# A change to a kernel

A Trainium2 kernel in Tile. Each change is traced through the code before it is run; then its result is given, and at the end why.

## The inputs

From the reference program:

~~~python
D_MODEL = 1024
BATCH = 1
SEQ = 512
DEPTH = 1
GRID_W = 64
CTX_LEN = 256
CHUNK = 64
HG_HEADS = 8
HG_DK = 128
HG_DV = 128
HG_WIDTH = HG_HEADS * HG_DK
MA_INNER = 2 * D_MODEL
MA_HEAD_DIM = 64
MA_HEADS = MA_INNER // MA_HEAD_DIM
MA_GROUPS = 8
MA_STATE = 128
MA_CONV = 5
MA_XB = MA_INNER + MA_GROUPS * MA_STATE
MA_XBC = MA_XB + MA_GROUPS * MA_STATE
PEER_HEADS = 8
PEER_NKEYS = 128
PEER_EXPERTS = PEER_NKEYS * PEER_NKEYS
PEER_TOPK = 16
PEER_DKEY = 256
PEER_BLOCK = 128
DN_ALPHA = (2.0 * DEPTH) ** 0.25
DN_BETA = (8.0 * DEPTH) ** -0.25
LN_EPS = 1e-6
STATE_SIZES = (HG_WIDTH, HG_WIDTH, HG_WIDTH, MA_XB, MA_HEADS, MA_HEADS)
READ_SIZES = (HG_WIDTH, HG_WIDTH, MA_GROUPS * MA_STATE, MA_INNER, D_MODEL, D_MODEL)
STATE_DIM = sum(STATE_SIZES)
IN_DIM = STATE_DIM + sum(READ_SIZES)
kernel_name = 'hybrid_hgrn2_ssd_peer_dit_block'
_first_inputs = setup_inputs
_narrow_inputs = setup_inputs
~~~

The reference program's inputs, by name, type and shape:

~~~text
x: float32 [1, 512, 1024]
c: float32 [1, 1024]
ctx: float32 [1, 256, 1024]
c_ctx: float32 [1024]
w_ada: float32 [1, 1024, 6144]
b_ada: float32 [1, 6144]
w_in: float32 [1, 1024, 13376]
hg_lb_logits: float32 [2, 2, 1024]
hg_norm_w: float32 [1, 128]
ma_conv_w: float32 [1, 4096, 5]
ma_conv_b: float32 [1, 4096]
ma_dt_bias: float32 [1, 2, 32]
ma_a_log: float32 [1, 2, 32]
ma_d: float32 [1, 32]
ma_norm_w: float32 [1, 2048]
w_branch_a: float32 [1, 1024, 1024]
w_branch_b: float32 [1, 2048, 1024]
w_out: float32 [1, 1024, 1024]
ln1_g: float32 [1, 1024]
ln1_b: float32 [1, 1024]
peer_wq: float32 [1, 1024, 2048]
peer_subkeys: float32 [1, 8, 2, 128, 128]
peer_u: float32 [1, 16384, 1024]
peer_v: float32 [1, 16384, 1024]
ln2_g: float32 [1, 1024]
ln2_b: float32 [1, 1024]
~~~

## The kernel

This version passes the check below. Parts that the changes do not touch are left out, as marked.

~~~python
import itertools
import math
from contextlib import ExitStack
import numpy as np
import concourse.bass as bass
import concourse.tile as tile
from concourse import mybir
F32 = mybir.dt.float32
F32R = mybir.dt.float32r
BF = mybir.dt.bfloat16
U8 = mybir.dt.uint8
I32 = mybir.dt.int32
# ... lines 13 to 18 left out
P = 128
D = 1024
KD = 8
T = 512
TT = 4
TC = 256
TA = T + TC
HEADS = 8
GROUPS = 8
EPS = 1e-6
ALPHA = 2.0 ** 0.25
EARLY = 9
# ... lines 31 to 39 stand in the diff
    cols = []
    for h in range(HEADS):
        cols += [O_FF + h * P, O_FB + h * P, O_IV + h * P, O_Q + h * P, O_OG + h * P]
    for g in range(GROUPS):
# ... lines 44 to 47 left out
def constants():
    i = np.arange(P)
    a = i[:, None]
    b = i[None, :]
    f = np.float32
    cst = [np.eye(P), a <= b, a >= b, a > b, a < b, np.ones((P, P)), np.broadcast_to(i.astype(f)[None, :], (P, P))]
    return np.ascontiguousarray(np.concatenate([np.asarray(x).astype(f) for x in cst], 1))
C_ID, C_LE, C_GE, C_GT, C_LT, C_ONE, C_IOTA = range(7)
class K:
# ... lines 57 to 59 left out
    def pool(self, name, bufs=1, space=None):
# ... lines 61 to 65 left out
    def setup(self):
        nc, a = self.nc, self.a
        self.cp = self.pool("consts")
        self.st = nc.gpsimd
        self.wp = self.pool("weights")
        self.dram = self.pool("dram", space=DRAM)
        self.pp_cm = self.tc.tile_pool(name="psum", bufs=1, space=PSUM)
        self.pp = self.pp_cm.__enter__()
        cst = self.cp.tile([P, 7, P], F32, name="cst")
# ... lines 75 to 78 left out
        self.ones_r = self.cp.tile([P, P], F32R, name="ones_r")
        nc.vector.tensor_copy(self.ones_r, self.ones)
        self.eps = self.cp.tile([P, 1], F32, name="eps")
# ... lines 82 to 84 left out
    def split(self, hi, lo, src):
        nc = self.nc
        return (nc.scalar.activation(hi, src, AF.Copy),
                nc.vector.tensor_tensor(lo, src, hi.bitcast(F32), op=ALU.subtract))
    def weights(self, src):
        return self.weights_split(*self.weights_load(src))
    def weights_load(self, src):
        w = self.wp.tile([P, KD, P], F32, name="w_raw", bufs=3)
        return w, self.nc.sync.dma_start(w, src)
    def weights_split(self, w, ld):
        wh = self.wp.tile([P, KD, P], F32R, name="w_hi", bufs=2)
        wl = self.wp.tile([P, KD, P], F32R, name="w_lo", bufs=2)
        self.w_ins = (ld,) + self.split(wh, wl, w)
        return wh, wl
    def mm3(self, ps, wts, xh, xl, sl, first=True, last=True, ks=range(KD)):
        nc = self.nc
        wh, wl = wts
        for k in ks:
            h, l = (xh[k][:, sl], xl[k][:, sl]) if isinstance(xh, list) else (xh[:, k, sl], xl[:, k, sl])
            nc.tensor.matmul(ps, lhsT=wh[:, k], rhs=h, start=first and k == ks[0], stop=False)
            nc.tensor.matmul(ps, lhsT=wh[:, k], rhs=l, start=False, stop=False)
            nc.tensor.matmul(ps, lhsT=wl[:, k], rhs=h, start=False, stop=last and k == ks[-1])
    def ada_setup(self):
        nc, a, cp = self.nc, self.a, self.cp
        cc = cp.tile([P, 2, KD], F32, name="cc")
        nc.sync.dma_start(cc, a["cc"])
        nc.scalar.activation(cc, cc, AF.Silu)
        self.cl = cp.tile([P, KD, 32], F32, name="cl")
        for i in range(2):
            nc.vector.tensor_copy(self.cl[:, :, 16 * i:16 * i + 16], cc[:, i].unsqueeze(2).to_broadcast([P, KD, 16]))
        self.bada = cp.tile([P, 48], F32, name="bada")
# ... lines 116 to 120 left out
    def ada_cols(self, blk, row):
        nc = self.nc
        tp = self.ps().rearrange("p (a b c d) -> p a b c d", a=4, b=4, c=2)
        for q in range(4):
            nc.tensor.transpose(tp[:, q].rearrange("p a b c -> p (a b c)"), row[:, q * P:(q + 1) * P], self.ident)
        md = self.cp.tile([P, 2, 4, 4], F32, name=f"mod{blk}")
# ... lines 127 to 130 left out
    def ada_rest(self):
        nc, a = self.nc, self.a
        for blk in (1, 2):
# ... lines 134 to 136 left out
                    w = self.wp.tile([P, D], F32, name="w_raw", bufs=3)
# ... lines 138 to 140 left out
            row = self.cp.tile([P, 512], F32, name=f"ada_row{blk}")
# ... lines 142 to 159 left out
    def ps(self, tag="wk", bufs=6):
        return self.pp.tile([P, 512], F32, name=tag, bufs=bufs)
# ... lines 162 to 167 left out
        for sl in (slice(0, T), slice(T, TA))[:2 if with_ctx else 1]:
            pt = self.ps("mm", 2)[:, :sl.stop - sl.start]
            self.mm3(pt, wts, self.uh, self.ul, sl)
            yield pt
    def tmp(self):
        return self.tpool.tile([P, T], F32, name="tmp", bufs=7)
    def silu_ps(self, dst, ps, n=T):
# ... lines 175 to 177 left out
        nc.scalar.activation(h, ps, AF.Copy, scale=0.5)
        nc.scalar.activation(t, ps, AF.Tanh, scale=0.5)
# ... lines 180 to 192 left out
        nc.scalar.activation(r, ps, AF.Ln, bias=self.eps, scale=1.0 / n)
        nc.scalar.activation(r, r, AF.Exp, scale=-0.5)
        return r
    def hgrn(self):
        nc, a = self.nc, self.a
        with self.tc.tile_pool(name="o", bufs=1, side="right", reuse_waits="tile") as op:
# ... lines 199 to 210 left out
                pa = self.ps("mm", 2)
# ... lines 212 to 215 left out
    def hgrn_heads(self):
        nc, a = self.nc, self.a
        with self.tc.tile_pool(name="hg", bufs=1, reuse_waits="tile") as hp:
# ... lines 219 to 231 left out
            nc.scalar.activation(e, e, AF.Exp)
# ... lines 233 to 239 left out
            cur, before = {}, iter(())
            for _ in self.hgrn_inputs(hp, 0, fm, fa, cur):
                pass
            for h in range(HEADS):
                nxt = {}
                scan = self.hgrn_scan(hp, h, mask, hw, cur)
                if h + 1 < HEADS:
                    plan = zip(HPLAN, self.hgrn_inputs(hp, h + 1, fm, fa, nxt))
                else:
                    self.dt_proj()
                    plan = zip(HLAST, self.gate_b)
                for steps, _ in plan:
                    for c in steps:
                        next(before if c == "b" else scan, None)
                cur, before = nxt, scan
            for _ in before:
                pass
    def hgrn_inputs(self, hp, h, fm, fa, res):
        nc = self.nc
        V, A = nc.vector, nc.scalar
        mul = ALU.mult
        F = hp.tile([P, 2, TA], F32, name="hg_F", bufs=2)
        Kk = hp.tile([P, 2, TA], F32, name="hg_K", bufs=2)
        for d in range(2):
            for n, p in enumerate(self.proj(5 * h + d, True)):
                A.activation(F[:, d, :TC] if n else F[:, d, TC:], p, AF.Tanh, scale=0.5)
                if n == 0:
                    yield
            V.tensor_scalar(F[:, d], F[:, d], fm[:, d, h:h + 1], fa[:, d, h:h + 1], op0=mul, op1=ALU.add)
            V.tensor_scalar(Kk[:, d], F[:, d], -1.0, 1.0, op0=mul, op1=ALU.add)
            yield
        vT = hp.tile([P, TA], F32, name="hg_vT")
        for n, p in enumerate(self.proj(5 * h + 2, True)):
            A.activation(vT[:, :TC] if n else vT[:, TC:], p, AF.Copy)
            if n == 0:
                yield
        v = hp.tile([P, 6, P], F32, name="hg_v", bufs=2)
        for i0, n in ((0, 2), (2, 4)):
# ... lines 278 to 280 left out
            A.activation(v[:, i0:i0 + n], tp[:, :n], AF.Copy)
        yield
# ... lines 283 to 289 left out
    def hgrn_scan(self, hp, h, mask, hw, inputs):
        nc = self.nc
        V, A = nc.vector, nc.scalar
        mul = ALU.mult
# ... lines 294 to 301 left out
        ps = self.ps().rearrange("p (a b) -> p a b", b=P)
# ... lines 303 to 308 left out
        cur, off = F, 0
        for lv in range(9):
# ... lines 311 to 356 left out
            cur, off = nxt, off + nb // 2
# ... lines 358 to 366 left out
        sp = self.ps().rearrange("p (a b) -> p a b", b=P)
# ... lines 368 to 379 left out
        yield
        pr = next(sums)
        r = self.rstd_ps(pr, P)
        o = self.tmp()
        V.tensor_tensor(o, po, r, op=mul)
        V.scalar_tensor_tensor(o, o, hw, sog, op0=mul, op1=mul)
        self.split(self.oh[h], self.ol[h], o)
    def dt_proj(self):
# ... lines 388 to 390 left out
        w = self.wp.tile([P, KD, 64], F32, name="w_raw", bufs=3)
        nc.sync.dma_start(w, a["w_dt"])
        wh = self.wp.tile([P, KD, 64], F32R, name="w_hi", bufs=2)
        wl = self.wp.tile([P, KD, 64], F32R, name="w_lo", bufs=2)
        self.split(wh, wl, w)
        pt, pc = self.ps("mm", 2)[:64], self.ps("mm", 2)[:64, :TC]
        self.mm3(pt, (wh, wl), self.uh, self.ul, slice(0, T))
        self.mm3(pc, (wh, wl), self.uh, self.ul, slice(T, TA))
# ... lines 399 to 402 left out
    def dt_stage(self):
        nc, a = self.nc, self.a
        V, A = nc.vector, nc.scalar
        mul, add = ALU.mult, ALU.add
        sc = self.tpool.tile
        self.wgt = sc([P, 6, 64], F32, name="wgt")
        self.est = sc([P, 5, 2, 32], F32, name="est")
        self.b_scr = self.dram.tile([2, 64, T], F32R, name="b_scr")
        self.l_hl = [sc([64, T], F32R, name=f"l_hl{i}") for i in range(2)]
        with self.tc.tile_pool(name="dt", bufs=1, reuse_waits="tile") as dp:
            col, x = self.dt_col, self.dt_x
            ea = dp.tile([64, 1], F32, name="dt_a")
            A.activation(ea, col[:, 1:2], AF.Exp)
            def t_(nm, dt=F32):
                return dp.tile([64, TA], dt, name="dt_" + nm)
            e, s, y, dt, dA = t_("e"), t_("s"), t_("y"), t_("dt"), t_("dA")
            A.activation(e, x, AF.Abs)
            A.activation(e, e, AF.Exp, scale=-1.0)
# ... lines 421 to 436 left out
            V.copy_predicated(lnd, small, x)
            dtt = dp.tile([P, 6, 64], F32, name="dt_tok")
            dAt = [dp.tile([P, 6, 64], F32, name=f"dA_tok{d}") for d in range(2)]
            for src in (dt, dA):
# ... lines 441 to 443 left out
                if src is dt:
                    A.activation(dtt, tp, AF.Copy)
                else:
                    for d in range(2):
                        V.memset(dAt[d], 0.0)
                        A.activation(dAt[d].rearrange("p c (g d h) -> p (c g) d h", d=2, h=4)[:, :, d],
                                     tp.rearrange("p c (g d h) -> p (c g) d h", d=2, h=4)[:, :, d], AF.Copy)
# ... lines 451 to 455 left out
            A.activation(l.rearrange("p (c t) -> p c t", t=P), lp, AF.Copy)
            self.split(self.l_hl[0], self.l_hl[1], l)
            bias = s[:, :T]
            V.tensor_tensor(bias, lnd[:, TC:], l, op=ALU.subtract)
            b_hl = [dp.tile([64, T], F32R, name=f"b_hl{i}") for i in range(2)]
            self.split(b_hl[0], b_hl[1], bias)
            for i in range(2):
                self.dma_r(self.b_scr[i], b_hl[i])
            wp_ = self.ps()[:, :384].rearrange("p (c n) -> p c n", n=64)
            for c in range(6):
                for d in range(2):
                    nc.tensor.matmul(wp_[:, c], lhsT=self.cst[:, (C_GT, C_LT)[d]], rhs=dAt[d][:, c], start=d == 0, stop=d == 1)
            A.activation(self.wgt, wp_, AF.Exp)
            V.tensor_tensor(self.wgt, self.wgt, dtt, op=mul)
            tp = self.ps()[:, :384]
            for d in range(2):
                nc.tensor.matmul(tp, lhsT=self.ones, rhs=dAt[d].rearrange("p c n -> p (c n)"), start=d == 0, stop=d == 1)
            tp = tp.rearrange("p (c g d h) -> p c g d h", c=6, g=8, d=2)
            A.activation(self.est[:, :, 0].rearrange("p c (g h) -> p c g h", h=4), tp[:, :5, :, 0], AF.Exp)
            for st, c in enumerate((1, 0, 5, 4, 3)):
                A.activation(self.est[:, st, 1].rearrange("p (g h) -> p g h", h=4), tp[:, c, :, 1], AF.Exp)
            self.dump("dt", dt)
            self.dump("wgt", self.wgt)
    def ssd(self):
        nc, a = self.nc, self.a
        V = nc.vector
        with self.tc.tile_pool(name="ssd", bufs=1, reuse_waits="tile") as sp:
            cw = sp.tile([P, 32, 6], F32, name="cw")
            nc.sync.dma_start(cw, a["conv"])
            V.tensor_scalar(cw, cw, 0.5, None, op0=ALU.mult)
            nw = sp.tile([P, 2, 16], F32, name="ma_nw")
            nc.sync.dma_start(nw, a["ma_cols"])
            LH = [sp.tile([24, 8, P], F32R, name=f"LH{i}") for i in range(2)]
            RH = [sp.tile([24, T], F32R, name=f"RH{i}") for i in range(2)]
            ES = sp.tile([24, 4, P], F32R, name="ES")
            for q in range(4):
                st = self.tmp()[:24]
                nc.sync.dma_start(st, a["ssd_sel"][:, q * T:(q + 1) * T])
                if q < 2:
                    dst = [LH[i][:, 4 * q:4 * q + 4].rearrange("p a b -> p (a b)") for i in range(2)]
                else:
# ... lines 497 to 506 stand in the diff
                V.memset(pads[i], 0.0)
                V.memset(padc[i], 0.0)
            self.yz = self.dram.tile([16, P, T], F32, name="yz_scr")
            cnt = [0]
            def conv(idx, ch, dst, with_ctx):
# ... lines 512 to 514 left out
                for n, p in enumerate(self.proj(idx, with_ctx)):
                    tok = n == 0
                    if tok:
                        nc.scalar.activation(pd[:, :, 2:10].rearrange("p w r -> p r w"),
                                             p.rearrange("p (r w) -> p r w", r=8), AF.Copy)
                    else:
                        nc.scalar.activation(pcx[:, 2:2 + TC], p, AF.Copy)
# ... lines 522 to 525 left out
                    ac = part(self.tmp())
# ... lines 527 to 529 left out
                    th = part(self.tmp())
                    nc.scalar.activation(th, ac, AF.Tanh)
                    V.scalar_tensor_tensor(part(dst[:, -T:] if tok else dst), th, 1.0, ac, op0=ALU.add, op1=ALU.mult)
                    yield
            gates = itertools.chain(self.gates_a(), self.gate_b)
            cur, before = {}, iter(())
            for _ in self.ssd_inputs(sp, 0, conv, cur):
# ... lines 537 to 543 stand in the diff
                    plan = zip(LAST, gates)
                for steps, _ in plan:
                    for c in steps:
                        next(before if c == "b" else scan, None)
                cur, before = nxt, scan
            for _ in before:
                pass
        self.yz_cm = self.tc.tile_pool(name="yz", bufs=1, side="right", reuse_waits="tile")
        yzp = self.yz_cm.__enter__()
        self.yzt = [[yzp.tile([P, KD, T], F32R, name=f"yz{i}{j}") for j in range(2)] for i in range(2)]
        def load_yz(k):
            w = self.wp.tile([P, 2, T], F32, name="w_raw", bufs=3)
            nc.sync.dma_start(w, self.yz[k:k + 2].rearrange("k p t -> p k t"))
            self.split(*(y[k // 8][:, k % 8:k % 8 + 2] for y in self.yzt), w)
        k = 0
        for _ in gates:
# ... lines 560 to 565 left out
    def gates_a(self):
        nc = self.nc
        for j in range(8):
            y = self.tmp()
            nc.sync.dma_start(y, self.ya[j])
            t = self.tmp()
            nc.scalar.activation(t, next(self.proj(88 + 2 * j, False)), AF.Tanh, scale=0.5)
            nc.vector.scalar_tensor_tensor(t, t, 1.0, y, op0=ALU.add, op1=ALU.mult)
            self.st.dma_start(self.gab[0, j], t)
            yield
    def gates_b(self):
        for j in range(8):
            t = self.tmp()
            self.nc.scalar.activation(t, next(self.proj(89 + 2 * j, False)), AF.Tanh, scale=0.5)
            self.st.dma_start(self.gab[1, j], t)
            yield
    def ssd_inputs(self, sp, g, conv, res):
        nc = self.nc
        V, A = nc.vector, nc.scalar
        mul, add = ALU.mult, ALU.add
        base = 40 + 6 * g
        xs = []
        for j in range(2):
            xs.append(sp.tile([P, TA], F32, name="xs", bufs=4))
            yield from conv(base + j, 2 * g + j, xs[j], True)
        B = sp.tile([P, TA], F32, name="Bc", bufs=2)
        yield from conv(base + 2, 16 + g, B, True)
        C = sp.tile([P, T], F32, name="Cc", bufs=2)
        z = []
        res.update(xs=xs, B=B, C=C, z=z)
        yield from conv(base + 3, 24 + g, C, False)
        for j in range(2):
            pz = next(self.proj(base + 4 + j, False))
            zz = sp.tile([P, T], F32, name="z", bufs=4)
            h, t = self.tmp(), self.tmp()
            pv = pz.rearrange("p (r w) -> p r w", r=8)
            A.activation(h.rearrange("p (w r) -> p r w", r=8), pv, AF.Copy, scale=0.5)
            A.activation(t.rearrange("p (w r) -> p r w", r=8), pv, AF.Tanh, scale=0.5)
# ... lines 604 to 610 stand in the diff
        xs, B, C, z = (inputs[k] for k in ("xs", "B", "C", "z"))
        for i in range(2):
            self.dma_r(RH[8 * i:8 * i + 8], self.l_hl[i][8 * g:8 * g + 8])
            self.dma_r(LH[16 + 4 * i:20 + 4 * i], self.b_scr[i, 8 * g:8 * g + 8].rearrange("p (c s) -> c p s", s=P))
        xt = sp.tile([P, 6, 256], F32, name="x_tok")
        for j in range(2):
            for i0, n in ((0, 2), (2, 4)):
# ... lines 618 to 620 left out
                A.activation(xt[:, i0:i0 + n, j * P:(j + 1) * P], tp[:, :n], AF.Copy)
        bt = sp.tile([P, 6, P], F32, name="B_tok")
        for i0, n in ((0, 2), (2, 4)):
# ... lines 624 to 626 left out
            A.activation(bt[:, i0:i0 + n], tp[:, :n], AF.Copy)
        yield
        xw = [sp.tile([P, 6, 256], F32, name=f"xw{d}") for d in range(2)]
        for d, c0, c1 in ((0, 0, 2), (1, 0, 2), (0, 2, 5), (1, 3, 6)):
            w = self.wgt[:, c0:c1, 8 * g + 4 * d:8 * g + 4 * d + 4].unsqueeze(3).to_broadcast([P, c1 - c0, 4, 64])
            V.tensor_tensor(xw[d][:, c0:c1].rearrange("p c (h n) -> p c h n", n=64),
                            xt[:, c0:c1].rearrange("p c (h n) -> p c h n", n=64), w, op=mul)
        hs = sp.tile([P, 5, 2, 256], F32, name="h_st")
        for st in range(5):
            ps = self.ps().rearrange("p (a b) -> p a b", b=256)
            for d, c in ((0, st), (1, (1, 0, 5, 4, 3)[st])):
                nc.tensor.matmul(ps[:, d], lhsT=bt[:, c], rhs=xw[d][:, c], start=True, stop=True)
            if st == 0:
                A.activation(hs[:, 0], ps, AF.Copy)
            else:
                w = self.est[:, st, :, 4 * g:4 * g + 4].unsqueeze(3).to_broadcast([P, 2, 4, 64])
                V.tensor_tensor(hs[:, st].rearrange("p d (h n) -> p d h n", n=64),
                                hs[:, st - 1].rearrange("p d (h n) -> p d h n", n=64), w, op=mul)
                V.tensor_tensor(hs[:, st], hs[:, st], ps, op=add)
        yield
        cbp = self.ps().rearrange("p (a b) -> p a b", b=P)
# ... lines 648 to 671 stand in the diff
        for j in range(2):
            if j:
                Ms = scores(j)
            yield
            yi = self.ps()
            for c in range(4):
                for hh in range(2):
# ... lines 679 to 684 stand in the diff
                nc.tensor.matmul(pe, lhsT=ES[:, 2 * d + j], rhs=RH, start=True, stop=True)
                E = self.tmp()
                A.activation(E, pe, AF.Exp)
                pi = self.ps()
                for c in range(4):
                    nc.tensor.matmul(pi[:, c * P:(c + 1) * P],
                                     lhsT=hs[:, 1 + (3 - c if d else c), d, j * P:(j + 1) * P],
# ... lines 692 to 697 stand in the diff
            V.scalar_tensor_tensor(y, xs[j][:, TC:], nw[:, 1, 2 * g + j:2 * g + j + 1], td[0], op0=mul, op1=add)
            if g == 0 and j == 0:
                self.dump("y0", y)
            V.tensor_tensor(z[j], y, z[j], op=mul)
            ys.append(z[j])
            yield
        sq = [self.tmp() for _ in ys]
# ... lines 705 to 708 left out
        yield
        r = self.rstd_ps(next(sums), 256)
        for j in range(2):
            i = 2 * g + j
            V.scalar_tensor_tensor(ys[j], ys[j], nw[:, 0, i:i + 1], r, op0=mul, op1=mul)
            self.st.dma_start(self.yz[i], ys[j])
            if "yz" in self.dbg:
                nc.sync.dma_start(self.dbg["yz"][i], ys[j])
    def merge(self):
        nc, a, tc = self.nc, self.a, self.tc
        V, A = nc.vector, nc.scalar
        mul, add, sub = ALU.mult, ALU.add, ALU.subtract
        self.tp_cm.__exit__(None, None, None)
        with ExitStack() as rs:
            gm = rs.enter_context(tc.tile_pool(name="gm", bufs=1, reuse_waits="tile"))
            g_t = gm.tile([P, D], F32, name="g_row")
            self.gate_row(2, g_t)
            self.g2 = self.dram.tile([P, D], F32, name="g2_scr")
# ... lines 727 to 735 left out
                    w = self.wp.tile([P, 4, 256], F32, name="w_raw", bufs=3)
# ... lines 737 to 740 left out
                pb = self.ps("mm", 2)
# ... lines 742 to 758 left out
            po = rs.enter_context(tc.tile_pool(name="post", bufs=1, side="right", reuse_waits="tile"))
            wo.append([po.tile([P, KD, 256], F32R, name=f"wo{i}") for i in range(2)])
            load_wo(3)
            row = {}
            for nm in ("ln1_g", "ln1_b"):
                row[nm] = po.tile([P, D], F32, name=nm)
                nc.sync.dma_start(row[nm], a[nm].to_broadcast([P, D]))
            self.x1 = self.dram.tile([TT, P, D], F32, name="x1_scr")
            xs, zs = [], []
            for i in range(TT):
                xs.append(po.tile([P, D], F32, name="x_in", bufs=4))
                nc.sync.dma_start(xs[i], a["x"][i * P:(i + 1) * P])
                A.activation(xs[i], xs[i], AF.Copy, scale=ALPHA)
            def out_proj(i, qs):
                for q in qs:
                    ps = self.ps("mm", 2)[:, :256]
# ... lines 775 to 778 left out
                    sl = slice(q * 256, (q + 1) * 256)
                    t = po.tile([P, 256], F32, name="g_mix", bufs=2)
                    V.tensor_tensor(t, ps, self.g1[:, sl], op=mul)
                    nc.gpsimd.tensor_tensor(xs[i][:, sl], xs[i][:, sl], t, op=add)
            self.acts = self.dram.tile([P, P, T], F32, name="act_scr")
            def tail(*tiles):
                z = [xs[i] for i in tiles]
                self.norm(po, [(x, x) for x in z], row["ln1_g"], row["ln1_b"])
                xn = [po.tile([P, D], F32, name="xn", bufs=2) for _ in z]
                self.norm(po, list(zip(z, xn)))
                for n, i in enumerate(tiles):
                    self.st.dma_start(self.x1[i], z[n])
                    if "x1" in self.dbg:
                        nc.sync.dma_start(self.dbg["x1"][i], z[n])
                    self.modulated_T(po, xn[n], self.uh, self.ul, self.sc2, self.sh2, slice(i * P, (i + 1) * P))
# ... lines 794 to 797 left out
            for i in (2, 3):
                out_proj(i, (0,))
            out_proj(2, (1, 2, 3))
            tail(0)
            out_proj(3, (1, 2, 3))
            tail(1)
            for e in range(EARLY):
                self.u_tile(e, slice(0, 256), gt()[:, :256])
            with tc.issue_after(self.n_ins[1].ins):
                tail(2, 3)
            self.dump("u2h", self.uh.bitcast(F32))
            self.dump("u2l", self.ul.bitcast(F32))
    def u_tile(self, e, sl, act):
        wts = self.weights(self.a["u"][e])
        ps = self.ps("mm", 2)[:, sl]
        self.mm3(ps, wts, self.uh, self.ul, sl)
        self.nc.scalar.activation(act, ps, AF.Gelu)
        self.st.dma_start(self.acts[e, :, sl], act)
    def route(self, pp, iT):
        nc, a = self.nc, self.a
        V, A = nc.vector, nc.scalar
        mul, add = ALU.mult, ALU.add
        sk = pp.tile([P, 16, P], F32, name="subk")
        nc.sync.dma_start(sk, a["subk"])
        s = [pp.tile([P, 16, P], F32, name=f"s{i}") for i in range(TT)]
        for n in range(16):
            wts = self.weights(a["wq"][n])
            pq = self.ps("mm", 2)
            self.mm3(pq, wts, self.uh, self.ul, slice(0, T))
            q = pp.tile([P, T], F32, name="q", bufs=2)
            A.activation(q, pq, AF.Copy)
            pc = self.ps().rearrange("p (a b) -> p a b", b=P)
            for i in range(TT):
                nc.tensor.matmul(pc[:, i], lhsT=q[:, i * P:(i + 1) * P], rhs=sk[:, n], start=True, stop=True)
            for i in range(TT):
                A.activation(s[i][:, n], pc[:, i], AF.Copy)
# ... lines 834 to 840 stand in the diff
            V.match_replace(src, val[:, :8], src, -3.0e38)
            V.max(val[:, 8:], src)
            V.max_index(idx[:, 8:], val[:, 8:], src)
        yield
        for i in range(TT):
            v = pp.tile([P, 8, 2, 16], F32, name="tk_v", bufs=2)
            ix = pp.tile([P, 8, 2, 16], U32, name="tk_i", bufs=2)
            for n in range(16):
                top16(s[i][:, n], v[:, n // 2, n % 2], ix[:, n // 2, n % 2])
                if n % 3 == 2:
                    yield
            xf = pp.tile([P, 8, 2, 16], F32, name="tk_f", bufs=2)
            V.tensor_copy(xf, ix)
            cand = big()
            V.tensor_tensor(cand.rearrange("p h (a b) -> p h a b", b=16), v[:, :, 0].unsqueeze(3).to_broadcast([P, 8, 16, 16]),
                            v[:, :, 1].unsqueeze(2).to_broadcast([P, 8, 16, 16]), op=add)
            tv = pp.tile([P, 8, 16], F32, name="tk_tv", bufs=2)
            pos = pp.tile([P, 8, 16], U32, name="tk_pos", bufs=2)
            for h in range(8):
                top16(cand[:, h], tv[:, h], pos[:, h])
                if h % 2 == 1:
                    yield
            top, tv = tv, pp.tile([P, 8, 16], F32, name="tk_e", bufs=2)
            V.tensor_tensor(tv, top, top[:, :, 0:1].to_broadcast([P, 8, 16]), op=ALU.subtract)
            A.activation(tv, tv, AF.Exp)
# ... lines 866 to 870 left out
            for j in range(2):
# ... lines 872 to 884 left out
                sel = pp.tile([P, 8, 16], F32, name="tk_sel", bufs=4)
# ... lines 886 to 905 left out
    def gates(self, gp, iT):
        nc = self.nc
        V, A = nc.vector, nc.scalar
# ... lines 909 to 911 left out
        for i in range(TT):
            stage = gp.tile([P, P, P], F32, name="stage")
            for t0 in range(0, P, 8):
# ... lines 915 to 925 left out
                for b in range(2):
# ... lines 927 to 932 left out
                    A.activation(stage[:, :, t1:t1 + 4].rearrange("p i t -> p t i"), ps, AF.Copy)
                yield
            for q in range(4):
                self.st.dma_start(self.G[i, :, 32 * q:32 * q + 32], stage[:, 32 * q:32 * q + 32])
    def peer(self):
        nc, a, tc = self.nc, self.a, self.tc
        V, A = nc.vector, nc.scalar
        self.G = self.dram.tile([TT, P, P, P], F32, name="G_scr")
        acts = self.acts
        vo = self.pool("v_ops")
        with tc.tile_pool(name="peer", bufs=1, reuse_waits="tile") as cp:
            iT = [cp.tile([P, T], BF, name=f"iT{j}") for j in range(5)]
# ... lines 945 to 951 stand in the diff
                    yield
            us = u_stage()
            with tc.tile_pool(name="route", bufs=1, reuse_waits="tile") as pp:
                rt = self.route(pp, iT)
                next(rt)
                for _ in rt:
                    next(us)
            with tc.tile_pool(name="gates", bufs=1, reuse_waits="tile") as gp:
                for n, _ in enumerate(self.gates(gp, iT)):
                    if n % 2:
                        next(us)
                for _ in us:
                    pass
        self.pp_cm.__exit__(None, None, None)
        mul, add, sub = ALU.mult, ALU.add, ALU.subtract
# ... lines 967 to 989 stand in the diff
                    n = e - P + NT
                    if n < 6:
                        vh, vl = (x.rearrange("p a b -> p (a b)")[:, n * D:(n + 1) * D].rearrange("p (a b) -> p a b", b=P)
                                  for x in (self.uh, self.ul))
                    else:
                        vh, vl = (vp.tile([P, KD, P], F32R, name=f"v_late{i}{n}") for i in range(2))
                    self.split(vh, vl, w)
                else:
                    vh, vl = self.weights(a["v"][e])
                return wh, wl, vh.rearrange("p a b -> p (a b)"), vl.rearrange("p a b -> p (a b)")
            def accum(e, i, wh, wl, vh, vl, js=(0, 1)):
                ts = slice(i * P, (i + 1) * P)
                for n, (w, v) in enumerate(((wh, vh), (wh, vl), (wl, vh))):
# ... lines 1003 to 1005 left out
            for e in range(P - NT):
                with ExitStack() as late:
                    if e < 2:
                        for ins in self.u_ins:
                            late.enter_context(tc.issue_after(ins.ins))
# ... lines 1011 to 1020 stand in the diff
                z = zs[i]
                for j in range(2):
                    for e in range(P - NT, P):
                        accum(e, i, *ops[e - P + NT], (j,))
                    sl = slice(j * 512, (j + 1) * 512)
                    t = vp.tile([P, T], F32, name="g_ffn", bufs=2)
                    V.tensor_tensor(t, acc[i][j], g2[:, sl], op=mul)
                    V.tensor_tensor(z[:, sl], z[:, sl], t, op=add)
                self.norm(vp, [(z, z)], row["ln2_g"], row["ln2_b"], 512)
                for j in range(2):
                    sl = slice(j * 512, (j + 1) * 512)
                    nc.sync.dma_start(self.out[i * P:(i + 1) * P, sl], z[:, sl])
    def norm(self, pool, xs, gain=None, shift=None, chunk=D):
        V = self.nc.vector
        mul, add = ALU.mult, ALU.add
        def col(nm, n=1):
            return [pool.tile([P, n], F32, name=nm, bufs=4) for _ in xs]
        st, mv, r, v, t, nb = col("ln_st", 12), col("ln_mv", 2), col("ln_r"), col("ln_v"), col("ln_t"), col("ln_nb")
        N = range(len(xs))
        parts = [slice(c, c + chunk) for c in range(0, D, chunk)]
# ... lines 1041 to 1087 left out
    def front(self):
        nc, a = self.nc, self.a
        V, A = nc.vector, nc.scalar
# ... lines 1091 to 1094 left out
        self.tp_cm = self.tc.tile_pool(name="tmp", bufs=1, reuse_waits="tile")
# ... lines 1096 to 1099 left out
        with self.tc.tile_pool(name="front", bufs=1, reuse_waits="tile") as fp:
            wv = a["w_ada"][:, :2 * D].rearrange("(k p) (j h c) -> h k p j c", p=P, j=2, h=2)
            xs, ws = [], [[], []]
            def load_x(src):
                xs.append(fp.tile([P, D], F32, name="x_in", bufs=6))
                nc.sync.dma_start(xs[-1], src)
            def load_ada(h):
                for k in range(KD):
                    ws[h].append(fp.tile([P, 2, 512], F32, name="ada_w", bufs=12))
# ... lines 1109 to 1132 left out
            def modulation(h):
                row = fp.tile([P, 256], F32, name="ada_row", bufs=2)
# ... lines 1135 to 1144 left out
            def modulate(h, n):
                sl = (slice(0, T), slice(T, TA))[n]
# ... lines 1147 to 1159 left out
            out = [(self.ps("mm", 2), self.ps()[:, :TC]) for _ in range(2)]
# ... lines 1161 to 1178 left out
def emit(tc, a, out, dbg=None, stop=None, skip=()):
    with ExitStack() as ctx:
        k = K(ctx, tc, a, out, dbg)
        for st in ST:
            if st not in skip:
                getattr(k, st)()
            if st == stop:
                return
def hg_masks():
    s = np.arange(P)[:, None]
    t = np.arange(P)[None, :]
    m = [((s >> (l + 1)) == (t >> (l + 1))) & ((s >> l) != (t >> l)) for l in range(7)]
    return np.ascontiguousarray(np.concatenate(m, 1).astype(np.int32))
def ssd_consts():
    sel = np.zeros((24, 2048), np.float32)
    lh = sel[:, :1024].reshape(24, 8, P)
    rh = sel[:, 1024:1536].reshape(24, 4, P)
    es = sel[:, 1536:].reshape(24, 4, P)
    for hl in range(2):
        for d in range(2):
            for h in range(4):
                row = hl * 8 + d * 4 + h
                lh[row, d * 4 + h] = 1.0
                es[row, d * 2 + h // 2, (h % 2) * 64:(h % 2) * 64 + 64] = 1.0
        for c in range(4):
# ... lines 1204 to 1211 stand in the diff
    return np.ascontiguousarray(np.stack([v[:, :, o:o + n] for o in cols]))
def c_(x):
    return np.ascontiguousarray(x)
def layout(x, c, ctx, c_ctx, w_ada, b_ada, w_in, hg_lb_logits, hg_norm_w,
           ma_conv_w, ma_conv_b, ma_dt_bias, ma_a_log, ma_d, ma_norm_w,
           w_branch_a, w_branch_b, w_out, ln1_g, ln1_b,
           peer_wq, peer_subkeys, peer_u, peer_v, ln2_g, ln2_b):
# ... lines 1219 to 1221 left out
    d["cc"] = c_(np.stack([c[0].reshape(KD, P).T, c_ctx.reshape(KD, P).T], 1))
# ... lines 1223 to 1227 left out
    d["hg_w"] = c_(hg_norm_w.reshape(P, 1))
    d["hg_mask"] = hg_masks()
    rows = np.arange(64).reshape(2, GROUPS, 4).transpose(1, 0, 2).reshape(64)
    d["w_dt"] = c_(blocks(w_in[0], [O_DT], 64)[0][:, :, rows])
# ... lines 1232 to 1238 stand in the diff
    d["w_out"] = c_(blocks(w_out[0], range(0, D, 256), 256).reshape(4, P, 2, 4, 256).transpose(0, 2, 1, 3, 4))
    d["ln1_g"], d["ln1_b"] = c_(ln1_g), c_(ln1_b)
    d["ln2_g"], d["ln2_b"] = c_(ln2_g), c_(ln2_b)
    d["wq"] = blocks(peer_wq[0], range(0, 2 * D, P))
# ... lines 1243 to 1247 left out
def kernel(**inputs):
    import concourse.bacc as bacc
    from concourse.bass_utils import run_bass_kernel_spmd
    arrays = layout(**{k: np.asarray(v) for k, v in inputs.items()})
# ... lines 1252 to 1254 left out
    out = nc.dram_tensor("out", (T, D), F32, kind="ExternalOutput").ap()
# ... lines 1256 to 1258 left out
    return r.results[0]["out"].reshape(1, T, D)
~~~

## The check

Each version is built for the chip and then run in the instruction-level simulator with its race detector on. The run must end, and the outputs must be finite and agree with the reference within bounds. A version can fail by a data race, a semaphore race, a deadlock, NaN or inf, wrong values, a read of memory that it has not written, or a refusal by the build. The simulator fills memory that was never written with NaN and refuses most reads of bytes that still belong to an earlier tile. Tile gives a tile its slot at its first write; tiles of one tag take their slots in the order in which the code first writes them, while other ready work may be reordered; a deadlock over slots is found when the kernel is built. The race detector takes semaphore waits and drains, with what follows from them, as order. Queue order serves between TensorE's matmuls and transposes, except in the row-tile case below; on another engine it does not order a compute instruction's write after an earlier compute instruction's read, whatever the distance. It also counts as data races, when nothing orders them, two engines on one PSUM bank and 32-partition quadrant, reads included; two matmuls from different row tiles of one tiling mode into one bank and quadrant; and two Pool instructions in which different Q7 cores both read or both write the same 16 partitions, the cores being counted from each operand's start partition. A wait on an engine's compute instruction covers its earlier compute instructions. Most reads of SBUF or PSUM bytes last written under another tensor's name are refused, padding included.

## Change 1, to the kernel above

~~~diff
--- before.py
+++ after.py
@@ -31,9 +31,8 @@
 NB = 1
 HPLAN = ("b", "s", "s", "ss", "s", "ss", "s", "ss")
 HLAST = ("bss", "sss", "sss", "ss")
-PLAN = ("b", "bs", "s", "", "bs", "", "s", "", "s")
+PLAN = ('b', 's', 'bs', 'bs', '', 'bs', 'bs', '', 'bs')
 LAST = ("bs", "bs", "bs", "s", "s", "s")
-NEG = -1e30
 O_FF, O_FB, O_IV, O_XH, O_B, O_DT = 0, 1024, 2048, 3072, 5120, 6144
 O_Q, O_OG, O_C, O_Z, O_GA, O_GB = 6208, 7232, 8256, 9280, 11328, 12352
 def w_in_blocks():
@@ -497,10 +496,10 @@
                     dst = RH if q == 2 else [ES.rearrange("p a b -> p (a b)")]
                 for d in dst:
                     V.tensor_copy(d, st)
-            ng = self.tmp()[:, :3 * P]
-            nc.sync.dma_start(ng, a["neg"])
-            neg = sp.tile([P, 3, P], BF, name="neg")
-            V.tensor_copy(neg.rearrange("p a b -> p (a b)"), ng)
+            ng = self.tmp()[:, :2 * P]
+            nc.sync.dma_start(ng, a["tri"])
+            tri = sp.tile([P, 2, P], BF, name="tri")
+            V.tensor_copy(tri.rearrange("p a b -> p (a b)"), ng)
             pads = [sp.tile([P, 64, 12], F32, name=f"pad{i}") for i in range(2)]
             padc = [sp.tile([P, TC + 4], F32, name=f"padc{i}") for i in range(2)]
             for i in range(2):
@@ -537,7 +536,7 @@
                 pass
             for g in range(GROUPS):
                 nxt = {}
-                scan = self.ssd_group(sp, g, cur, LH[g % 2], RH[g % 2], ES, neg, nw)
+                scan = self.ssd_group(sp, g, cur, LH[g % 2], RH[g % 2], ES, tri, nw)
                 if g + 1 < GROUPS:
                     plan = zip(PLAN, self.ssd_inputs(sp, g + 1, conv, nxt))
                 else:
@@ -604,7 +603,7 @@
             V.scalar_tensor_tensor(zz, t, 1.0, h, op0=add, op1=mul)
             z.append(zz)
             yield
-    def ssd_group(self, sp, g, inputs, LH, RH, ES, neg, nw):
+    def ssd_group(self, sp, g, inputs, LH, RH, ES, tri, nw):
         nc = self.nc
         V, A = nc.vector, nc.scalar
         mul, add = ALU.mult, ALU.add
@@ -648,24 +647,22 @@
         for c in range(4):
             nc.tensor.matmul(cbp[:, c], lhsT=B[:, TC + c * P:TC + (c + 1) * P], rhs=C[:, c * P:(c + 1) * P],
                              start=True, stop=True)
-        cb = sp.tile([P, T], F32, name="CB")
-        A.activation(cb.rearrange("p (a b) -> p a b", b=P), cbp, AF.Copy)
+        cb = [sp.tile([P, 4, P], F32, name=f"CB{d}") for d in range(2)]
+        for d in range(2):
+            V.tensor_tensor(cb[d], cbp, tri[:, d:d + 1].to_broadcast([P, 4, P]), op=mul)
         def scores(j):
             Ms = []
             for hh in range(2):
                 L = []
                 for d in range(2):
                     ps = self.ps()
-                    nc.tensor.matmul(ps, lhsT=LH[:, 4 * d + 2 * j + hh], rhs=RH, start=True, stop=False)
-                    nc.tensor.matmul(ps.rearrange("p (a b) -> p a b", b=P), lhsT=neg[:, 2],
-                                     rhs=neg[:, d:d + 1].to_broadcast([P, 4, P]), start=False, stop=True)
-                    le = sp.tile([P, T], F32, name="Lm", bufs=4)
+                    nc.tensor.matmul(ps, lhsT=LH[:, 4 * d + 2 * j + hh], rhs=RH, start=True, stop=True)
+                    le = sp.tile([P, T], F32, name="Lm", bufs=5)
                     A.activation(le, ps, AF.Exp)
+                    V.scalar_tensor_tensor(le, le, 3e38, cb[d].rearrange("p a b -> p (a b)"), op0=ALU.min, op1=mul)
                     L.append(le)
-                M = sp.tile([P, T], F32, name="Mm", bufs=2)
-                V.tensor_tensor(M, L[0], L[1], op=add)
-                V.tensor_tensor(M, M, cb, op=mul)
-                Ms.append(M)
+                V.tensor_tensor(L[0], L[0], L[1], op=add)
+                Ms.append(L[0])
             return Ms
         Ms = scores(0)
         ys = []
@@ -679,6 +676,7 @@
                     nc.tensor.matmul(yi[64 * hh:64 * hh + 64, c * P:(c + 1) * P],
                                      lhsT=xt[:, 2 + c, (2 * j + hh) * 64:(2 * j + hh) * 64 + 64],
                                      rhs=Ms[hh][:, c * P:(c + 1) * P], start=True, stop=True)
+            yield
             td = []
             for d in range(2):
                 pe = self.ps()
@@ -692,6 +690,8 @@
                                      rhs=C[:, c * P:(c + 1) * P], start=True, stop=True)
                 V.tensor_tensor(E, E, pi, op=mul)
                 td.append(E)
+                if not d:
+                    yield
             V.tensor_tensor(td[0], td[0], td[1], op=add)
             V.tensor_tensor(td[0], td[0], yi, op=add)
             y = self.tmp()
@@ -834,7 +834,7 @@
         iota = pp.tile([P, 16, 16], BF, name="iota16")
         V.tensor_copy(iota, self.cst[:, C_IOTA, :16].unsqueeze(2).to_broadcast([P, 16, 16]))
         def big():
-            return pp.tile([P, 8, 256], F32, name="big", bufs=2)
+            return pp.tile([P, 8, 256], F32, name="big")
         def top16(src, val, idx):
             V.max(val[:, :8], src)
             V.max_index(idx[:, :8], val[:, :8], src)
@@ -945,7 +945,7 @@
             def u_stage():
                 for e in range(P):
                     sl = slice(256 if e < EARLY else 0, T)
-                    act = cp.tile([P, T], F32, name="act", bufs=6)[:, sl]
+                    act = cp.tile([P, T], F32, name="act", bufs=4)[:, sl]
                     self.u_tile(e, sl, act)
                     if e == P - 5:
                         self.u_ins = self.w_ins
@@ -967,23 +967,25 @@
         NT = 8
         with tc.tile_pool(name="vst", bufs=1, reuse_waits="tile") as vp, \
                 tc.tile_pool(name="v_ps", bufs=1, space=PSUM, reuse_waits="tile") as pp:
+            zs = [vp.tile([P, D], F32, name=f"x1_{i}") for i in range(TT)]
             g2 = vp.tile([P, D], F32, name="g2")
-            nc.sync.dma_start(g2, self.g2)
-            row = {}
-            for nm in ("ln2_g", "ln2_b"):
-                row[nm] = vp.tile([P, D], F32, name=nm)
-                nc.sync.dma_start(row[nm], a[nm].to_broadcast([P, D]))
+            row = {nm: vp.tile([P, D], F32, name=nm) for nm in ("ln2_g", "ln2_b")}
             acc = [[pp.tile([P, T], F32, name=f"acc{i}{j}") for j in range(2)] for i in range(TT)]
+            def gated(e):
+                at = vo.tile([P, 2, T], F32, name="at", bufs=2)
+                nc.sync.dma_start(at, acts[e:e + 2].rearrange("e p t -> p e t"))
+                g = vo.tile([P, TT, 2, P], F32, name="g", bufs=2)
+                nc.sync.dma_start(g, self.G[:, :, e:e + 2].rearrange("i p e t -> p i e t"))
+                av = at.rearrange("p e (i t) -> p e i t", t=P)
+                V.tensor_tensor(av, av, g.rearrange("p i e t -> p e i t"), op=mul)
+                return at
             def operands(e):
                 late = e >= P - NT
-                at = vo.tile([P, T], F32, name="at", bufs=2)
-                nc.sync.dma_start(at, acts[e])
-                g = vo.tile([P, TT, P], F32, name="g", bufs=2)
-                nc.sync.dma_start(g, self.G[:, :, e].rearrange("i p t -> p i t"))
-                V.tensor_tensor(at, at, g.rearrange("p i t -> p (i t)"), op=mul)
-                wh = (vp if late else vo).tile([P, T], F32R, name="Wh_l" if late else "Wh", bufs=NT if late else 2)
-                wl = (vp if late else vo).tile([P, T], F32R, name="Wl_l" if late else "Wl", bufs=NT if late else 2)
-                self.split(wh, wl, at)
+                if e % 2 == 0:
+                    self.gated = gated(e)
+                wh, wl = ((vp if late else vo).tile([P, T], F32R, name=nm + "_l" * late, bufs=NT if late else 2)
+                          for nm in ("Wh", "Wl"))
+                self.split(wh, wl, self.gated[:, e % 2])
                 if late:
                     w = self.wp.tile([P, KD, P], F32, name="w_raw", bufs=3)
                     nc.sync.dma_start(w, a["v"][e])
@@ -1011,10 +1013,11 @@
                     op = operands(e)
                 for i in range(TT):
                     accum(e, i, *op)
+            nc.sync.dma_start(g2, self.g2)
+            for nm in row:
+                nc.sync.dma_start(row[nm], a[nm].to_broadcast([P, D]))
             ops = [operands(e) for e in range(P - NT, P)]
-            zs = []
             for i in range(TT):
-                zs.append(vp.tile([P, D], F32, name=f"x1_{i}"))
                 nc.sync.dma_start(zs[i], self.x1[i])
                 A.activation(zs[i], zs[i], AF.Copy, scale=ALPHA)
             for i in range(TT):
@@ -1204,8 +1207,8 @@
             rh[16 + hl * 4 + c, c] = 1.0
     s = np.arange(P)[:, None]
     t = np.arange(P)[None, :]
-    neg = [np.where(s <= t, 0.0, NEG), np.where(s >= t, 0.0, NEG), np.eye(P)]
-    return sel, np.ascontiguousarray(np.concatenate(neg, 1).astype(np.float32))
+    tri = [s <= t, s >= t]
+    return sel, np.ascontiguousarray(np.concatenate(tri, 1).astype(np.float32))
 def blocks(w, cols, n=P):
     k = w.shape[0] // P
     v = w.reshape(k, P, w.shape[1]).transpose(1, 0, 2)
@@ -1232,7 +1235,7 @@
     d["dt_col"] = c_(np.stack([ma_dt_bias[0].reshape(64)[rows], ma_a_log[0].reshape(64)[rows]], 1))
     d["conv"] = c_(np.concatenate([ma_conv_w[0].reshape(32, P, 5), ma_conv_b[0].reshape(32, P, 1)], 2).transpose(1, 0, 2))
     d["ma_cols"] = c_(np.stack([ma_norm_w[0].reshape(16, P).T, np.repeat(ma_d[0], 64).reshape(16, P).T], 1))
-    d["ssd_sel"], d["neg"] = ssd_consts()
+    d["ssd_sel"], d["tri"] = ssd_consts()
     cols = [j * P for j in range(8)]
     d["w_a"] = blocks(w_branch_a[0], cols)
     d["w_b"] = c_(blocks(w_branch_b[0], cols).reshape(8, P, 2, KD, P).transpose(0, 2, 1, 3, 4).reshape(16, P, KD, P))
~~~

### Trace

1. The diff, hunk by hunk:
 - `PLAN` becomes nine new entries and `NEG` goes.
 - `a["neg"]` [P,3P] becomes `a["tri"]` [P,2P]; tile `tri` [P,2,P] in BF.
 - `ssd_group` takes `tri`, at the call and in the signature.
 - `CB` becomes `CB0`/`CB1`, masked from PSUM. The mask matmul is dropped, `Lm` has 5 slots, `Mm` is gone, and the clamp and multiply run in place.
 - A `yield` follows the `yi` matmuls, and another follows d=0.
 - `big` goes to one slot and `act` to 4.
 - In `peer`, `gated` loads two experts at a time, and the `g2`, `row` and `zs` tiles are created early but loaded later.
 - `ssd_consts` and `layout` return and bind `tri`.

2. Mask constants. `tri = [s <= t, s >= t]` concatenates to [128,256], which matches `ng` [:, :2*P] and `tri` [P,2,P]. The DMA writes `ng`, and VectorE copies it into all of `tri` before any `cb`. Values 0 and 1 are exact in BF. Closed.

3. Do masked entries give NaN? Without the -1e30 term, `exp` may reach inf on the masked side. `scalar_tensor_tensor(le, le, 3e38, cb[d]..., op0=ALU.min, op1=mul)` first turns inf into 3e38, and 3e38 times 0 is 0. On the kept side, decays do not grow. `cb[d]` reads one PSUM operand, `cbp`, and one SBUF operand; the Trainium skill's PSUM page allows one PSUM tensor input for VectorE. L0*cb0 + L1*cb1 equals the old (L0+L1)*cb. Closed.

4. Segments of `ssd_group`, counted by yields after the change:
 - s1: DMAs, `xt`, `bt`.
 - s2: `xw`, `hs`.
 - s3: `cbp`, `cb`, `scores(0)`.
 - s4: `yi` for j=0.
 - s5: d=0.
 - s6: d=1 and `y`.
 - s7: `scores(1)`.
 - s8: `yi` for j=1.
 - s9: d=0.
 - s10: d=1 and `y`.
 - s11: squares.
 - s12: norm and store.
 The old code had 8 segments and the old `PLAN` held 5 "s" and 3 "b", so the left-out lines hide no yield. The new `PLAN` holds 6 "s" and 6 "b", which sum to 12. `ssd_inputs` yields 2+2+2+1+2 = 9, matching nine entries.

5. Interleaving in iteration 1, where `before` is scan 0 after s6 and `scan` is scan 1, primed:
 - entry 0: s7
 - entry 1: s1'
 - entry 2: s8, s2'
 - entry 3: s9, s3'
 - entry 4: none
 - entry 5: s10, s4'
 - entry 6: s11, s5'
 - entry 7: none
 - entry 8: s12, s6'
 In the old order, the whole j=1 remainder (`yi`, `pe`, `pi`) ran in entry 0, before s1'. Now s1' and s2' precede parts of the older scan, so single-slot tiles need a check.

6. `xt` ("x_tok", one slot). The first write of `xt` for group 1 is in s1', while s8 still reads `xt` of group 0. Does that jam? Its transposes presumably go through `self.ps()`; those lines are left out. Four such PSUM tiles would be held of six "wk" slots, the two for `bt` would drain, since `bt` of group 0 was last read in s2, and `yi` of s8 could take a slot. Its matmuls release `xt` and the four tiles. This one resolves on that count.

7. `hs` ("h_st"). The line `hs = sp.tile([P, 5, 2, 256], F32, name="h_st")` has no `bufs`, and the pool is `bufs=1`, so there is one slot. Group 0's `hs` is read by `lhsT=hs[:, 1 + (3 - c if d else c), d, ...]` in s9 and s10. Group 1's first write is `A.activation(hs[:, 0], ps, AF.Copy)` in s2', entry 2, ahead of both in code order. It must wait until the `pi` matmuls of s9 and s10 are done.

8. Can s9 and s10 go on meanwhile? Count the "wk" tag, `ps(self, tag="wk", bufs=6)`:
 - `yi` of s8 (group 0, j=1) is first written in entry 2 before s2'. Its last reader is `V.tensor_tensor(td[0], td[0], yi, op=add)` in s10. One slot held.
 - s2' runs `for st in range(5): ps = self.ps()` with matmuls into each. The st=0 tile is read by the blocked `activation`. Those for st=1..4 are read by `V.tensor_tensor(hs[:, st], hs[:, st], ps, op=add)`, which also writes the blocked `hs`. Five slots held.
 - The total is 1 + 5 = 6, all six.
 - s9 then asks for `pe = self.ps()`, the seventh, and after it `pi`.

9. Could `pe` overtake the five? Tiles of one tag are first written in code order, and s2' is traced in entry 2 before s9 in entry 3, so `pe` comes after all five. Could any of the six free itself? `yi` needs `td[0]` and `td[1]`, hence `pe` and `pi` of s9 and s10. The five need the `h_st` slot, hence `pi` of s9 and s10. `pi` is a "wk" tile after `pe`. The "mm" tag's two slots are separate and give no room. The cycle is closed: `pe` waits for a wk slot, the slot for `hs` of group 1, and that for `pi`. It arises at g=1 on every schedule, since it follows from slot counts and tag order alone.

10. Other new waits. Tile `xs[1]` of the group after is first written at input 2, while s10 reads the old one. `tmp` (7 slots) would then hold two `ac`/`th` pairs, plus at most two of E, E and `y` at once, and would still move. `z` slots wait for s12 similarly. `CB0`/`CB1` of the new group are written in s3', after s7's reads, so they are clean. `Lm` with five slots: tiles of s7 are consumed in s8 before s3' needs four more.

11. `peer` hunks. `gated(e)` runs for even e and serves e and e+1; P - NT = 120 is even, so the late set starts on a fresh pair. Its 4-D `g` view as "p e i t" matches `av`. `g2` and `row` are loaded before the final loop reads them. `zs[i]` is written by its DMA before scaling. `big` at one slot: `cand` serialises with its later user; the lines 872 to 884 that may hold another `big` are left out, so nothing rests on it. `act` with four slots only waits on stores.

12. Weighing: the arithmetic of the mask change holds and the operands look legal. The certain fault is the wk/h_st cycle of steps 7 to 9, met while slots are assigned, before any value or race could be seen. The forecast is a deadlock found at build.

Verdict before the run: it deadlocks (chance of passing: 4 in 100).

### Result

The version deadlocked.

~~~text
DeadlockException: Deadlock detected!
Tile h_st_6011 (needed by I-6015, InstActivation from kernel.py::639) is waiting for a slot of tag 'h_st' (without tag= or offset=, a tile's tag is its name) of pool 'ssd' (bufs=1); all of that tag's slots are held by h_st_5501.
Tile xs_5954 (needed by I-5995, InstTensorScalarPtr from kernel.py::531) is waiting for a slot of tag 'xs' (without tag= or offset=, a tile's tag is its name) of pool 'ssd' (bufs=4); all of that tag's slots are held by xs_5070, xs_5340, xs_5453, xs_5819.
Tile wk_6071 (needed by I-6072, InstMatmult from kernel.py::683) is waiting for a slot of tag 'wk' (without tag= or offset=, a tile's tag is its name) of pool 'psum' (bufs=6); all of that tag's slots are held by wk_5996, wk_6012, wk_6016, wk_6021, wk_6026, wk_6031.
Tile mm_6380 (needed by I-6381, InstMatmult from kernel.py::103) is waiting for a slot of tag 'mm' (without tag= or offset=, a tile's tag is its name) of pool 'psum' (bufs=2); all of that tag's slots are held by mm_6280, mm_6317.
Tile w_hi_6669 (needed by I-6671, InstActivation from kernel.py::86) is waiting for a slot of tag 'w_hi' (without tag= or offset=, a tile's tag is its name) of pool 'weights' (bufs=2); all of that tag's slots are held by w_hi_6376, w_hi_6511.
Tile w_raw_6865 (needed by I-6866, InstDMACopy from kernel.py::92) is waiting for a slot of tag 'w_raw' (without tag= or offset=, a tile's tag is its name) of pool 'weights' (bufs=3); all of that tag's slots are held by w_raw_6667, w_raw_6768, w_raw_6828.
If the tiles on a line above must be live at the same time, raise bufs= for their tag or give some of them another tag.
  line 1259, in kernel: with tile.TileContext(nc) as tc:
~~~

## Trying a fix

Steps 7 to 9: `h_st_6011` waits behind `h_st_5501`; `wk_6071` is `pe`, `wk_5996` is `yi`, and `wk_6012` to `wk_6031` are the five state tiles. `PLAN` must trace s10 before s2'. `LAST`, with three "b", would also drop an older group's tail; it needs five.

~~~diff
--- before.py
+++ after.py
@@ -32,6 +32,6 @@
 HPLAN = ("b", "s", "s", "ss", "s", "ss", "s", "ss")
 HLAST = ("bss", "sss", "sss", "ss")
-PLAN = ('b', 's', 'bs', 'bs', '', 'bs', 'bs', '', 'bs')
-LAST = ("bs", "bs", "bs", "s", "s", "s")
+PLAN = ("bb", "bs", "bs", "", "bs", "s", "s", "s", "s")
+LAST = ("bbbs", "bs", "bs", "sss", "s", "sss")
 O_FF, O_FB, O_IV, O_XH, O_B, O_DT = 0, 1024, 2048, 3072, 5120, 6144
 O_Q, O_OG, O_C, O_Z, O_GA, O_GB = 6208, 7232, 8256, 9280, 11328, 12352
~~~

Seven "s" plus five "b" make twelve. s8 precedes s1', and s10 precedes both s2' and the later `xs[1]`, so in code order `x_tok`, `h_st`, `xs` and `z` never exceed their slots; `wk` holds little across yields. `LAST` finishes group 6. No tile grows. Remaining risks are what the early stop hid: the single `big`, and inf before the clamp. Chance of passing: 77 in 100.

The patched version produced NaN or inf.

~~~text
NonfiniteError: dt.float32@wk_5617_set:[[512, 128], [1, 512]]_acted has 9095 nonfinite elements, 13.87786865234375%
~~~

### A second try, on top of the first

The first try cured the deadlock; a fault that it hid now shows. The message names an activated value of `wk_5617` with 9095 nonfinite elements, 13.88% of [128, 512]. No printed line maps that number, but it is likely the `ps` of `scores`, whose `A.activation(le, ps, AF.Exp)` lost the -1e30 term. On the masked side the decay difference has the other sign, so it can pass about 88.7, where fp32 `exp` overflows. The change's `3e38` minimum comes after the activation, and the check refuses the inf there. The exponent must be bounded before `exp`: at 80 the result is about 5.5e34, finite, and the zero in `cb[d]` removes it. Kept exponents are a nonpositive decay plus ln dt, far below 80, so they pass unchanged. `E` takes decays only.

~~~diff
--- before.py
+++ after.py
@@ -659,6 +659,7 @@
                     nc.tensor.matmul(ps, lhsT=LH[:, 4 * d + 2 * j + hh], rhs=RH, start=True, stop=True)
                     le = sp.tile([P, T], F32, name="Lm", bufs=5)
-                    A.activation(le, ps, AF.Exp)
-                    V.scalar_tensor_tensor(le, le, 3e38, cb[d].rearrange("p a b -> p (a b)"), op0=ALU.min, op1=mul)
+                    V.tensor_scalar(le, ps, 80.0, None, op0=ALU.min)
+                    A.activation(le, le, AF.Exp)
+                    V.tensor_tensor(le, le, cb[d].rearrange("p a b -> p (a b)"), op=mul)
                     L.append(le)
                 V.tensor_tensor(L[0], L[0], L[1], op=add)
~~~

`le` is now finite on both sides of the mask, and zero times a finite value is exact. VectorE reads `ps` as its only PSUM input, and the three steps on `le` are ordered by Tile. No tile, slot or segment is added, so the slot counts stay. What remains is the unrun code after this point, mainly the paired loads in `peer`, and the chance that `wk_5617` belongs to another activation. Chance of passing: 86 in 100.

The patched version passed the check.

The run confirms both repairs together: the build ends and values agree, though nothing ran on a chip. It cures the fault and keeps both yields, but gives up the fused minimum and multiply and some interleaving of group tails. By arithmetic, the change's own minimum already turned inf into 3e38 and the zero in `cb[d]` removed it, so the second patch leaves the intended values as they were and only keeps the intermediate value finite for the check. No printed line maps `wk_5617`; that it is the `ps` of `scores` rests on the pass, since the second patch touches nothing else. The `LAST` mend and the `peer` hunks were not tested alone. `PLAN` "must" is too strong: a second `h_st` slot would break the cycle, space permitting. The nonpositive decay in kept exponents and "`E` takes decays only" rest on left-out lines.

## Why change 1 failed

The build stopped on the first of three faults. A tag gives slots in code order, so `pe` cannot overtake the state tiles; the check's text says so. Before the change, `yi`, `pe`, `pi` and `y` were one segment at entry 0, ahead of the next group's state.

The second fault is a nonfinite value. The check refuses an inf where an activation writes it, even if the next instruction would clamp it. The old -1e30 term, added in PSUM before `exp`, drove every masked exponent far below zero, so no inf arose. A minimum after the `exp` still gives the right product but does not keep the inf from being written; a minimum before it does.

The third shows in the code alone. In this kernel a group's segments must all be run by its plan and the next one's, except for the last group, which the loop over `before` after the plans finishes. The old `PLAN` ran five of eight and `LAST` had three "b". The changed `PLAN` ran six of twelve and `LAST` still had three, so group 6 would have lost s10 to s12: the d=1 part and `y` of j=1, the squares, the norm and the stores.

On a chip. The build stops while the instructions are being ordered, so no program exists and nothing reaches a chip.

The trace in hindsight. The forecast was right about the deadlock. Steps 7 to 9 decided it and hold. The twelve segments and the nine input yields recount correctly, and step 10 saw the `xs` wait that the message lists.

Step 3 fell short. It let `exp` reach inf and closed because the minimum came next, but the run after the first patch was refused for nonfinite values, and it passed once the exponent was bounded first. Step 4 summed `PLAN` to twelve but did not hold `LAST` against it: three "b" cannot finish the six segments left of group 6. The step 12 sentence that the arithmetic of the mask change holds is right for the final values; like step 3, it does not weigh the check's refusal of the inf in between. Step 5 calls scan 1 primed, but no line runs it before its first "s"; the order that the step lists is right all the same.

Step 6 rested on left-out transposes and step 10's `tmp` count on left-out conv lines. The `peer` hunks of step 11 are in the patched version, which passed.

To carry over. When yields or a plan string move a later group's single-slot tile write ahead of the earlier group's last reads, count the PSUM slots that the blocked segment holds and check that the earlier reads can still get theirs. Recount the last plan too, so that no group's tail is dropped. Where a check refuses nonfinite intermediate values, bound an exponent before `exp`, since a bound on its result comes too late for the check.
